# A change to a kernel

A Trainium2 kernel in Tile. Each change is traced through the code before it is run; then its result is given, and at the end why.

## The inputs

From the reference program:

~~~python
D_MODEL = 1024
BATCH = 1
SEQ = 512
DEPTH = 2
N_A = DEPTH // 2
N_B = DEPTH - N_A
MIX_W = D_MODEL
MEM_W = D_MODEL
IN_W = MIX_W + MEM_W
POOL_WINDOWS = (2, 4, 8, 16)
N_POOL = len(POOL_WINDOWS)
POOL_C = MIX_W // N_POOL
DIFF_HEADS = 4
DIFF_HD = 128
DIFF_VD = 2 * DIFF_HD
Q_BLOCK = 128
SUBLN_EPS = 1e-5
ROPE_THETA = 500000.0
ROT_DIM = DIFF_HD // 4
N_MEM = 256
MEM_HEADS = 4
MEM_HD = MEM_W // MEM_HEADS
D_FF = ((8 * D_MODEL // 3 + 255) // 256) * 256
NORM_EPS = 1e-6
kernel_name = "yoco_pool_diffattn_memory_block"
_drawn_inputs = setup_inputs
def setup_inputs(seed: int = 0) -> dict:
    key = jax.random.key(seed)
    ks = jax.random.split(key, 24)
    f32 = jnp.float32
    def nrm(k, shape, fan_in):
        return jax.random.normal(k, shape, f32) * (fan_in ** -0.5)
    def gain(k, shape):
        return 1.0 + 0.02 * jax.random.normal(k, shape, f32)
    return {
        "x": jax.random.normal(ks[0], (BATCH, SEQ, D_MODEL), f32),
        "mem": jax.random.normal(ks[1], (BATCH, N_MEM, D_MODEL), f32),
        "w_in": nrm(ks[2], (DEPTH, D_MODEL, IN_W), D_MODEL),
        "w_out": nrm(ks[3], (DEPTH, IN_W, D_MODEL), IN_W),
        "g_mix": gain(ks[4], (DEPTH, D_MODEL)),
        "g_ffn": gain(ks[5], (DEPTH, D_MODEL)),
        "w_gate": nrm(ks[6], (DEPTH, D_MODEL, D_FF), D_MODEL),
        "w_up": nrm(ks[7], (DEPTH, D_MODEL, D_FF), D_MODEL),
        "w_down": nrm(ks[8], (DEPTH, D_FF, D_MODEL), D_FF),
        "g_mem": gain(ks[9], (DEPTH, D_MODEL)),
        "w_mem_kv": nrm(ks[10], (DEPTH, D_MODEL, 2 * MEM_W), D_MODEL),
        "pool_w": nrm(ks[11], (N_A, N_POOL, POOL_C, POOL_C), POOL_C),
        "pool_scale": 1.0 + 0.1 * jax.random.normal(ks[12], (N_A, MIX_W), f32),
        "g_kv": gain(ks[13], (D_MODEL,)),
        "w_kv": nrm(ks[14], (D_MODEL, DIFF_HEADS * 2 * DIFF_HD + DIFF_HEADS * DIFF_VD), D_MODEL),
        "lam_q1": 0.1 * jax.random.normal(ks[15], (N_B, DIFF_HD), f32),
        "lam_k1": 0.1 * jax.random.normal(ks[16], (N_B, DIFF_HD), f32),
        "lam_q2": 0.1 * jax.random.normal(ks[17], (N_B, DIFF_HD), f32),
        "lam_k2": 0.1 * jax.random.normal(ks[18], (N_B, DIFF_HD), f32),
        "g_subln": gain(ks[19], (N_B, DIFF_VD)),
        "g_final": gain(ks[20], (D_MODEL,)),
    }
def setup_inputs(seed=0):
    import zlib
    import numpy as np
    out = dict(_drawn_inputs(seed))
    spreads = {}
    factors = {'g_mix': 3.506,
     'g_ffn': 2.816,
     'g_mem': 8.0,
     'g_kv': 4.97,
     'g_subln': 8.0,
     'g_final': 2.945}
    for name, (base, spread) in spreads.items():
        noise = np.random.default_rng([zlib.crc32(name.encode()), seed]).standard_normal(out[name].shape)
        drawn = base * np.exp(spread * noise) if base else spread * noise
        out[name] = __import__('jax').numpy.asarray(drawn.astype(out[name].dtype))
    for name, factor in factors.items():
        out[name] = (out[name] * factor).astype(out[name].dtype)
    return out
~~~

## The kernel

This version passes the check below.

~~~python
import math
from contextlib import ExitStack
import concourse.bass as bass
import concourse.tile as tile
from concourse import mybir
from concourse._compat import with_exitstack
F32 = mybir.dt.float32
F32R = mybir.dt.float32r
BF16 = mybir.dt.bfloat16
I32 = mybir.dt.int32
AF = mybir.ActivationFunctionType
ALU = mybir.AluOpType
AX = mybir.AxisListType
P = 128
D = 1024
S = 512
NM = 256
DFF = 2816
KD = D // P
KF = DFF // P
NT = S // P
HEADS = 4
HD = 128
WINDOWS = (2, 4, 8, 16)
NORM_EPS = 1e-6
SUBLN_EPS = 1e-5
LAMBDA_INIT = 0.8 - 0.6 * math.exp(-0.3 * 1)
G_MIX, G_FFN, G_MEM, G_KV, G_FINAL, G_POOL, G_SUB = 0, 16, 32, 48, 56, 64, 72
N_GAIN = 74
N_ACT = 54
N_TMP = 9
N_WR = 3
N_WH = 3
AHEAD = 2
R_SM = 5.0
R_T = 2.2
R_DP = 5.5
R_DS = 3.2
R_N = 2.7
R_X = 1.0
R_ROPE = 7.5
class Pace:
    def __init__(self):
        self.now, self.due = 0.0, {}
    def at(self, event, delay=0.0):
        self.due[event] = self.now + delay
    def when(self, ready):
        return ready if isinstance(ready, float) else self.due.get(ready, math.inf)
    def run(self, tasks):
        tasks = [[t, self.now] for t in tasks]
        while tasks:
            task = next((t for t in tasks if self.when(t[1]) <= self.now), None)
            if task is None:
                self.now = min(self.when(t[1]) for t in tasks)
                assert self.now < math.inf
                continue
            task[1] = self.now
            step = next(task[0], None)
            if step is None:
                tasks.remove(task)
            elif step[0] == "pe":
                self.now += step[1]
                task[1] = self.now
            elif step[0] == "rest":
                task[1] = self.now + step[1]
            elif step[0] == "need":
                task[1] = step[1]
            else:
                tasks.insert(0, [step[1], self.now])
@with_exitstack
def trunk(ctx, tc, xT, memT, w_in, w_out, w_out1, w_gate, w_up, w_down, w_mk, w_mv, pool_w, w_k, w_v,
          gains, lams, c_ident, c_mask, c_rope, c_cnt, out):
    nc = tc.nc
    V, A = nc.vector, nc.scalar
    pace = Pace()
    const = ctx.enter_context(tc.tile_pool(name="const", bufs=1))
    res = ctx.enter_context(tc.tile_pool(name="res", bufs=1))
    act = ctx.enter_context(tc.tile_pool(name="act", bufs=N_ACT))
    big = ctx.enter_context(tc.tile_pool(name="big", bufs=2))
    wr = ctx.enter_context(tc.tile_pool(name="wr", bufs=N_WR))
    wh = ctx.enter_context(tc.tile_pool(name="wh", bufs=N_WH))
    wl = ctx.enter_context(tc.tile_pool(name="wl", bufs=N_WH))
    tmp = ctx.enter_context(tc.tile_pool(name="tmp", bufs=N_TMP))
    sml = ctx.enter_context(tc.tile_pool(name="sml", bufs=8))
    st = ctx.enter_context(tc.tile_pool(name="st", bufs=2))
    ps_mm = ctx.enter_context(tc.tile_pool(name="ps_mm", bufs=4, space=bass.MemoryType.PSUM))
    ps_sc = ctx.enter_context(tc.tile_pool(name="ps_sc", bufs=2, space=bass.MemoryType.PSUM))
    ps_tr = ctx.enter_context(tc.tile_pool(name="ps_tr", bufs=2, space=bass.MemoryType.PSUM))
    def at(name="a"):
        return act.tile([P, S], F32R, tag="a", name=name)
    def bt(name="b"):
        return big.tile([P, 4, S], F32R, tag="b", name=name)
    def tt(name="t"):
        return tmp.tile([P, S], F32, tag="t", name=name)
    def mmps(name="mm"):
        return ps_mm.tile([P, S], F32, tag="mm", name=name)
    def trps(name="tr"):
        return ps_tr.tile([P, S], F32, tag="tr", name=name)
    def small(n, name):
        return sml.tile([P, n], F32, tag=f"s{n}", name=name)
    f = lambda ap: ap.bitcast(F32)
    def mm(ps, l, r, start, stop):
        tc.keep_in_program_order(nc.tensor.matmul(ps, lhsT=l, rhs=r, start=start, stop=stop))
    def tr(out, in_):
        tc.keep_in_program_order(nc.tensor.transpose(out=out, in_=in_, identity=ident))
    def group(ps, terms, first=True, last=True):
        n = len(terms)
        for i, (l, r) in enumerate(terms):
            mm(ps, l, r, first and i == 0, last and i == n - 1)
            if i % 6 == 5 or i == n - 1:
                yield "pe", (i % 6 + 1) * r.shape[-1] / 2370
    def three(whi, wlo, xhi, xlo):
        return [(whi, xhi), (whi, xlo), (wlo, xhi)]
    def split(src, hi, lo, scale=None):
        if scale is None:
            A.copy(out=hi, in_=src)
            V.tensor_tensor(out=lo, in0=src, in1=f(hi), op=ALU.subtract)
        else:
            A.activation(out=hi, in_=src, func=AF.Copy, scale=scale)
            V.scalar_tensor_tensor(out=lo, in0=src, scalar=scale, in1=f(hi), op0=ALU.mult, op1=ALU.subtract)
    plan, loaded, used = [], [], [0]
    def load_w(src, kt, cols, pieces=1):
        raw = wr.tile([P, kt, cols], F32, tag="w", name="raw")
        hi = wh.tile([P, kt, cols], F32R, tag="w", name="whi")
        lo = wl.tile([P, kt, cols], F32R, tag="w", name="wlo")
        n = kt // pieces
        for i in range(pieces):
            s = slice(i * n, (i + 1) * n)
            nc.sync.dma_start(out=raw[:, s, :], in_=src[:, s, :])
            split(raw[:, s, :], hi[:, s, :], lo[:, s, :])
        return hi, lo
    def load_to(n):
        while len(loaded) < min(n, len(plan)):
            loaded.append(load_w(*plan[len(loaded)]))
    def weights():
        used[0] += 1
        load_to(used[0] + AHEAD)
        return loaded[used[0] - 1]
    def unit(loads, go, need=None):
        plan.extend(loads)
        return go, need
    def stream(units):
        for go, need in units:
            if need is not None:
                yield "need", need
            yield from go()
    g_sb = const.tile([P, N_GAIN], F32, name="g_sb")
    nc.scalar.dma_start(out=g_sb, in_=gains)
    def gain(base, k):
        return g_sb[:, base + k:base + k + 1]
    h = [res.tile([P, S], F32, tag=f"h{k}", name=f"h{k}") for k in range(KD)]
    ident = const.tile([P, P], F32, name="ident")
    ident_b = const.tile([P, P], BF16, name="ident_b")
    ones_d = const.tile([P, 2], F32, name="ones_d")
    V.memset(ones_d, 1.0 / D)
    ones_s = const.tile([P, 2], F32, name="ones_s")
    V.memset(ones_s, 1.0 / 256)
    A.copy(out=small(2, "warm"), in_=ones_s)
    class Sums:
        def __init__(self, n=S):
            self.n, self.first, self.acc = n, None, None
        def add(self, t):
            sq = tt("sq")[:, :self.n]
            A.activation(out=sq, in_=t, func=AF.Square)
            if self.first is None:
                self.first = sq
            elif self.acc is None:
                self.acc = tt("acc")[:, :self.n]
                V.tensor_tensor(out=self.acc, in0=self.first, in1=sq, op=ALU.add)
            else:
                V.tensor_tensor(out=self.acc, in0=self.acc, in1=sq, op=ALU.add)
    def columns(acc, n, ones, eps, name, more=None):
        ps = trps("ps_st")
        for i in range(n):
            mm(ps[:, 2 * i:2 * i + 2], acc[:, i * P:(i + 1) * P], ones, True, True)
        v, t = small(n, "var"), small(n, "nt")
        y = sml.tile([P, n], F32, tag=f"r{n}", name=name)
        if more is None:
            V.tensor_scalar_add(v, ps[:, 0:2 * n:2], eps)
        else:
            V.tensor_tensor(out=v, in0=ps[:, 0:2 * n:2], in1=more, op=ALU.add)
        V.tensor_scalar(out=y.bitcast(I32), in0=v.bitcast(I32), scalar1=-0.5, scalar2=float(0x5F3759DF),
                        op0=ALU.mult, op1=ALU.add)
        for _ in range(3):
            V.tensor_tensor(out=t, in0=v, in1=y, op=ALU.mult)
            V.scalar_tensor_tensor(out=t, in0=t, scalar=-0.5, in1=y, op0=ALU.mult, op1=ALU.mult)
            V.scalar_tensor_tensor(out=y, in0=t, scalar=1.5, in1=y, op0=ALU.add, op1=ALU.mult)
        return y
    def rows(cols, n):
        ps = trps("ps_row")
        for i in range(n):
            tr(ps[:, i * P:(i + 1) * P], cols[:, i:i + 1].broadcast_to([P, P]))
        return ps[:, :n * P]
    def norm_rows(sums, n, rest, event, dst, cols=None):
        yield "rest", rest
        y = columns(sums.acc, n, ones_d, NORM_EPS, "rc")
        if cols is not None:
            V.tensor_copy(out=cols, in_=y)
        yield "pe", 0.1
        yield "rest", R_N
        A.copy(out=dst, in_=rows(y, n))
        pace.at(event, 1.0)
        yield "pe", 0.4
    class Norm:
        def __init__(self, base):
            self.base, self.xs, self.sums = base, ([], []), Sums()
        def __call__(self, k):
            x_split(self.base, k, self.xs)
            self.sums.add(h[k])
    def x_split(base, k, xs):
        a, b = at(f"xh{k}"), at(f"xl{k}")
        split(h[k], a, b, gain(base, k))
        xs[0].append(a)
        xs[1].append(b)
    def tile_of(src, kt=KD, pieces=1):
        return [(src[:, ks:min(ks + KD, kt), :], min(KD, kt - ks), P, pieces) for ks in range(0, kt, KD)]
    def proj(ps, xs, kt=KD):
        for ks in range(0, kt, KD):
            n = min(KD, kt - ks)
            whi, wlo = weights()
            terms = []
            for k in range(n):
                terms += three(whi[:, k, :], wlo[:, k, :], xs[0][ks + k], xs[1][ks + k])
            yield from group(ps, terms, ks == 0, ks + n == kt)
    m_row = const.tile([P, NM], F32, name="m_row")
    m_col = const.tile([P, NM // P], F32, name="m_col")
    mem_x, mem_k, mem_v, mem_q = {}, {}, {}, {}
    mo = {0: [], 1: []}
    def mem_load(j):
        t = tt("memraw")
        nc.sync.dma_start(out=t.rearrange("p (k m) -> p k m", k=2), in_=memT[:, 2 * j:2 * j + 2, :])
        return t
    def mem_split(l, j, raw, ms):
        a, b = at("mh"), at("ml")
        for i in range(2):
            sl = slice(i * NM, (i + 1) * NM)
            split(raw[:, sl], a[:, sl], b[:, sl], gain(G_MEM + 8 * l, 2 * j + i))
            ms[0].append(a[:, sl])
            ms[1].append(b[:, sl])
    def mem_keys(l, n, need=None, pieces=1):
        def go():
            kh, kl = at("mkh"), at("mkl")
            pss = []
            for i in range(2):
                ps = mmps("mk")
                yield from proj(ps[:, :NM], mem_x[l])
                pss.append(ps)
            yield "need", "m_row"
            for i, ps in enumerate(pss):
                sl = slice(i * NM, (i + 1) * NM)
                t = tt("mk32")
                V.tensor_tensor(out=t[:, :NM], in0=ps[:, :NM], in1=m_row, op=ALU.mult)
                split(t[:, :NM], kh[:, sl], kl[:, sl])
            mem_k[l, n] = kh, kl
            pace.at(("mk", l, n), 2.5)
        return unit(tile_of(w_mk[l, 2 * n], pieces=pieces) + tile_of(w_mk[l, 2 * n + 1]), go, need)
    def token_major(src, xs, nt, cols, store, event, need=None):
        def go():
            w = [weights() for _ in range(2)]
            x, out = xs(), []
            for t2 in range(nt // 2):
                ps = mmps("v")
                a, b = at("vh"), at("vl")
                for m in range(2):
                    t = 2 * t2 + m
                    tk = slice(t * P, (t + 1) * P)
                    o = slice(m * 256, (m + 1) * 256)
                    terms = []
                    for k in range(KD):
                        whi, wlo = w[k // 4]
                        terms += three(x[0][k][:, tk], x[1][k][:, tk], whi[:, k % 4, :], wlo[:, k % 4, :])
                    yield from group(ps[:, o], terms)
                for m in range(2):
                    t = 2 * t2 + m
                    o = slice(m * 256, (m + 1) * 256)
                    split(ps[:, o], a[:, o], b[:, o], cols[:, t:t + 1])
                out.append((a, b))
            store[event[1:]] = out
            pace.at(event, 2.0)
        return unit([(src[c], 4, 256) for c in range(2)], go, need)
    def mem_values(l, n):
        return token_major(w_mv[l, n], lambda: mem_x[l], 2, m_col, mem_v, ("mv", l, n))
    def mem_queries(l, n, xs, need=None):
        def go():
            mem_q[l, n] = []
            for i in range(2):
                ps = mmps("mq")
                yield from proj(ps, xs())
                a, b = at("mqh"), at("mql")
                split(ps, a, b)
                mem_q[l, n].append((a, b))
            pace.at(("mq", l, n), 2.0)
        return unit(tile_of(w_in[l, KD + 2 * n]) + tile_of(w_in[l, KD + 2 * n + 1]), go, need)
    def mem_chain(l, scales):
        for n in range(HEADS):
            yield "need", ("mk", l, n)
            yield "need", ("mq", l, n)
            pos, neg = scales()
            kh, kl = mem_k[l, n]
            q = mem_q[l, n]
            probs = []
            for pair in range(NT // 2):
                ps = ps_sc.tile([P, 2, NM], F32, tag="sc", name="msc")
                for j in range(2):
                    sl = slice((2 * pair + j) * P, (2 * pair + j + 1) * P)
                    terms = []
                    for i in range(2):
                        kk = slice(i * NM, (i + 1) * NM)
                        terms += three(q[i][0][:, sl], q[i][1][:, sl], kh[:, kk], kl[:, kk])
                    yield from group(ps[:, j, :], terms)
                c = slice(2 * pair, 2 * pair + 2)
                mx, sm = small(2, "mx"), small(2, "sm")
                V.tensor_reduce(out=mx, in_=ps, axis=AX.X, op=ALU.max)
                V.tensor_tensor(out=mx, in0=mx, in1=neg[:, c], op=ALU.mult)
                p = tt("mp").rearrange("p (j m) -> p j m", j=2)
                for j in range(2):
                    A.activation(out=p[:, j, :], in_=ps[:, j, :], func=AF.Exp, bias=mx[:, j:j + 1],
                                 scale=pos[:, 2 * pair + j:2 * pair + j + 1], accum_out=sm[:, j:j + 1])
                V.reciprocal(out=sm, in_=sm)
                for j in range(2):
                    V.tensor_scalar_mul(p[:, j, :], p[:, j, :], sm[:, j:j + 1])
                probs.append(p)
            pace.at(("ms", l, n))
            t = bt("mpt")
            for pair, p in enumerate(probs):
                yield "rest", (R_SM, 1.0)[pair]
                ps = trps("mtr").rearrange("p (m j t) -> p m j t", m=2, j=2)
                for m in range(2):
                    for j in range(2):
                        tr(ps[:, m, j, :], p[:, j, m * P:(m + 1) * P])
                yield "pe", 0.5
                sl = slice(pair * NM, (pair + 1) * NM)
                split(ps.rearrange("p m j t -> p m (j t)"), t[:, 0:2, sl], t[:, 2:4, sl])
            yield "rest", R_T
            yield "need", ("mv", l, n)
            (vh, vl), = mem_v[l, n]
            for i in range(2):
                ps = mmps("mo")
                terms = []
                for m in range(2):
                    sl = slice(m * 256 + i * P, m * 256 + (i + 1) * P)
                    terms += three(vh[:, sl], vl[:, sl], t[:, m, :], t[:, 2 + m, :])
                yield from group(ps, terms)
                a, b = at("moh"), at("mol")
                split(ps, a, b)
                mo[l].append((a, b))
            pace.at(("mo", l, n), 2.0)
    def out_half(src, tiles, need=None, after=None):
        def one(j):
            def go():
                t = tiles()
                ps = mmps("wo")
                yield from proj(ps, ([a for a, _ in t], [b for _, b in t]))
                V.tensor_tensor(out=h[j], in0=ps, in1=h[j], op=ALU.add)
                if after is not None:
                    after(j)
            return unit(tile_of(src[j]), go, need)
        return [one(j) for j in range(KD)]
    def out_quarter(src, tiles, need=None, after=None):
        def two(jj):
            def go():
                t = tiles()
                whi, wlo = weights()
                for i in range(2):
                    j = 2 * jj + i
                    ps = mmps("wo")
                    sl = slice(i * P, (i + 1) * P)
                    terms = []
                    for k in range(4):
                        terms += three(whi[:, k, sl], wlo[:, k, sl], *t[k])
                    yield from group(ps, terms)
                    V.tensor_tensor(out=h[j], in0=ps, in1=h[j], op=ALU.add)
                    if after is not None:
                        after(j)
            return unit([(src[jj], 4, 256)], go, need)
        return [two(jj) for jj in range(KD // 2)]
    def ffn_up(l, norm, rb, hid):
        stock = []
        def one(j):
            def go():
                if j == 0:
                    big_h, big_l = bt("hidh"), bt("hidl")
                    for i in range(4):
                        stock.append((big_h[:, i, :], big_l[:, i, :]))
                pg, pu = mmps("gate"), mmps("up")
                yield from proj(pg, norm.xs)
                if j > 0:
                    t1 = gate(pg)
                yield from proj(pu, norm.xs)
                if j == 0:
                    yield "need", ("rbf", l)
                    t1 = gate(pg)
                t2 = tt("t2")
                V.tensor_tensor(out=t2, in0=pu, in1=rb[l], op=ALU.mult)
                V.tensor_tensor(out=t2, in0=t1, in1=t2, op=ALU.mult)
                a, b = stock[j] if j < 4 else (at("hh"), at("hl"))
                split(t2, a, b)
                hid[0].append(a)
                hid[1].append(b)
            return unit(tile_of(w_gate[l, j]) + tile_of(w_up[l, j]), go)
        def gate(pg):
            t1 = tt("t1")
            V.tensor_tensor(out=t1, in0=pg, in1=rb[l], op=ALU.mult)
            A.activation(out=t1, in_=t1, func=AF.Silu)
            return t1
        return [one(j) for j in range(KF)]
    def ffn_down(l, hid, after, n_tiles=KD):
        def one(j):
            def go():
                ps = mmps("down")
                yield from proj(ps, hid, KF)
                V.tensor_tensor(out=h[j], in0=ps, in1=h[j], op=ALU.add)
                after(j)
            return unit(tile_of(w_down[l, j], KF), go)
        return [one(j) for j in range(n_tiles)]
    mix0 = {}
    zs = {}
    cnt = const.tile([P, 16], F32, name="cnt")
    def pool_in(g):
        w = WINDOWS[g]
        def go():
            pss = []
            if g == order[0]:
                yield "need", "x"
            for i in range(2):
                ps = mmps("z")
                yield from proj(ps, norm0.xs)
                pss.append(ps)
            yield "need", "rb0"
            zs[g] = []
            for ps in pss:
                u = tt("u")
                V.tensor_tensor(out=u, in0=ps, in1=rb0, op=ALU.mult)
                s, d = u, 1
                while d < w:
                    n = tt("win")
                    V.tensor_tensor(out=n[:, d:], in0=s[:, d:], in1=s[:, :S - d], op=ALU.add)
                    A.copy(out=n[:, :d], in_=s[:, :d])
                    s, d = n, 2 * d
                o = tt("pooled")
                V.scalar_tensor_tensor(out=o[:, w:], in0=s[:, w:], scalar=1.0 / w, in1=u[:, w:],
                                       op0=ALU.mult, op1=ALU.subtract)
                V.tensor_tensor(out=o[:, :w], in0=s[:, :w], in1=cnt[:, :w], op=ALU.mult)
                V.tensor_tensor(out=o[:, :w], in0=o[:, :w], in1=u[:, :w], op=ALU.subtract)
                a, b = at("ph"), at("pl")
                split(o, a, b)
                zs[g].append((a, b))
            pace.at(("z", g), 5.0)
        return unit(tile_of(w_in[0, 2 * g]) + tile_of(w_in[0, 2 * g + 1]), go)
    def pool_out(g):
        def go():
            whi, wlo = weights()
            mix0[g] = []
            for e in range(2):
                ps = mmps("py")
                sl = slice(e * P, (e + 1) * P)
                terms = []
                for c in range(2):
                    terms += three(whi[:, c, sl], wlo[:, c, sl], *zs[g][c])
                yield from group(ps, terms)
                a, b = at("mixh"), at("mixl")
                split(ps, a, b, gain(G_POOL, 2 * g + e))
                mix0[g].append((a, b))
        return unit([(pool_w[g], 2, 2 * P)], go, ("z", g))
    diff_q, diff_k, diff_v = {}, {}, {}
    mix1 = []
    rope = const.tile([64, 2, S], F32, name="rope")
    swap = [(i + 16) % 32 for i in range(32)]
    scale = HD ** -0.5
    def roped(srcs, rb=None):
        ts = []
        for ps in srcs:
            t = tt("r32")
            if rb is None:
                A.copy(out=t, in_=ps)
            else:
                V.tensor_tensor(out=t, in0=ps, in1=rb, op=ALU.mult)
            ts.append(t)
        g, r = tt("rg"), tt("rs")
        A.copy(out=g[:32, :], in_=ts[0][:32, :])
        A.copy(out=g[32:64, :], in_=ts[1][32:64, :])
        V.stream_shuffle(out=r[:64, :], in_=g[:64, :], mask=swap)
        V.tensor_tensor(out=r[:64, :], in0=r[:64, :], in1=rope[:, 1, :], op=ALU.mult)
        V.tensor_tensor(out=g[:64, :], in0=g[:64, :], in1=rope[:, 0, :], op=ALU.mult)
        out = []
        for c, t in enumerate(ts):
            sl = slice(32 * c, 32 * c + 32)
            V.tensor_tensor(out=t[sl, :], in0=g[sl, :], in1=r[sl, :], op=ALU.add)
            a, b = at("rh"), at("rl")
            split(t, a, b)
            out.append((a, b))
        return out
    def diff_qk(src, n, xs, store, event, rb=None, need=None):
        def go():
            pss = []
            for c in range(2):
                ps = mmps("qk")
                yield from proj(ps, xs())
                pss.append(ps)
            store[n] = roped(pss, rb)
            pace.at((event, n), R_ROPE)
        return unit(tile_of(src[2 * n]) + tile_of(src[2 * n + 1]), go, need)
    def diff_values(n):
        return token_major(w_v[n], lambda: xk, NT, rc1, diff_v, ("dv", n))
    def diff_scores(n, probs, s0):
        yield "need", ("dk", n)
        yield "need", ("dq", n)
        for i in range(NT):
            w_ = (i + 1) * P
            w = max(w_, 256)
            qs = slice(i * P, (i + 1) * P)
            mx, s1 = small(2, "dmx"), small(1, "s1")
            pr = []
            for c in range(2):
                ps = ps_sc.tile([P, S], F32, tag="sc", name="dsc")
                (qh, ql), (kh, kl) = diff_q[n][c], diff_k[n][c]
                for z, (l_, r_) in enumerate(three(qh[:, qs], ql[:, qs], kh[:, :w], kl[:, :w])):
                    mm(ps[:, :w], l_, r_, z == 0, False)
                mm(ps[:, i * P:w_], ident_b, mask_b, False, True)
                yield "pe", 3 * w / 2370 + 0.06
                V.tensor_reduce(out=mx[:, c:c + 1], in_=ps[:, :w_], axis=AX.X, op=ALU.max)
                V.tensor_tensor(out=mx[:, c:c + 1], in0=mx[:, c:c + 1], in1=neg1[:, 1, i:i + 1], op=ALU.mult)
                p = tt("dp")
                A.activation(out=p[:, :w_], in_=ps[:, :w_], func=AF.Exp, bias=mx[:, c:c + 1],
                             scale=pos1[:, 1, i:i + 1], accum_out=s0[:, i:i + 1] if c == 0 else s1)
                pr.append(p)
            V.reciprocal(out=s1, in_=s1)
            V.scalar_tensor_tensor(out=s1, in0=s1, scalar=neg_lam, in1=s0[:, i:i + 1], op0=ALU.mult, op1=ALU.mult)
            V.scalar_tensor_tensor(out=pr[0][:, :w_], in0=pr[1][:, :w_], scalar=s1, in1=pr[0][:, :w_],
                                   op0=ALU.mult, op1=ALU.add)
            probs.append(pr[0])
            pace.at(("dp", n, i), R_DP)
            if i == 0:
                pace.at(("ds", n))
            yield "rest", R_DS
    def diff_chain():
        for n in range(HEADS):
            s0, probs = small(NT, "s0"), []
            yield "spawn", diff_scores(n, probs, s0)
            yield "need", ("ds", n)
            ah, al = bt("ath"), bt("atl")
            V.memset(f(ah[:, 3, 256:384]), 0.0)
            V.memset(f(al[:, 3, 256:384]), 0.0)
            for i in range(NT):
                yield "need", ("dp", n, i)
                ps = trps("dtr").rearrange("p (j t) -> p j t", j=NT)
                for j in range(i + 1):
                    tr(ps[:, j, :], probs[i][:, j * P:(j + 1) * P])
                yield "pe", 0.11 * (i + 1)
                sl = slice(i * P, (i + 1) * P)
                split(ps[:, :i + 1, :], ah[:, :i + 1, sl], al[:, :i + 1, sl])
            yield "rest", R_T
            yield "need", ("dv", n)
            v = diff_v[n,]
            o32, sq = [], []
            for e in range(2):
                ps = mmps("do")
                for j in range(NT):
                    lo_ = min(j * P, 256)
                    vh, vl = v[j // 2]
                    col = slice((j % 2) * 256 + e * P, (j % 2) * 256 + (e + 1) * P)
                    yield from group(ps[:, lo_:], three(vh[:, col], vl[:, col], ah[:, j, lo_:], al[:, j, lo_:]),
                                     j == 0, j == NT - 1)
                o = tt("o32")
                A.copy(out=o, in_=ps)
                s = tt("osq")
                A.activation(out=s, in_=o, func=AF.Square)
                o32.append(o)
                sq.append(s)
            V.tensor_tensor(out=sq[0], in0=sq[0], in1=sq[1], op=ALU.add)
            yield "spawn", sub_norm(n, o32, sq[0], s0)
    def sub_norm(n, o32, acc, s0):
        yield "rest", 3.0
        e0 = small(NT, "e0")
        V.scalar_tensor_tensor(out=e0, in0=s0, scalar=SUBLN_EPS, in1=s0, op0=ALU.mult, op1=ALU.mult)
        y = columns(acc, NT, ones_s, None, "rco", more=e0)
        yield "pe", 0.1
        yield "rest", R_N
        ro = rows(y, NT)
        yield "pe", 0.4
        for e in range(2):
            V.scalar_tensor_tensor(out=o32[e], in0=o32[e], scalar=g_sub[:, e:e + 1], in1=ro, op0=ALU.mult, op1=ALU.mult)
            a, b = at("dh"), at("dl")
            split(o32[e], a, b)
            mix1.append((a, b))
        pace.at(("mix", n), 3.0)
    norm0, norm1, xk = Norm(G_MIX), Norm(G_MIX + 8), ([], [])
    norm_f = [Norm(G_FFN), Norm(G_FFN + 8)]
    rbf = {}
    hids = [([], []), ([], [])]
    half = [Sums(NM) for _ in range(2)]
    rb0 = st.tile([P, S], F32, tag="rb", name="rb0")
    x0, x1 = lambda: norm0.xs, lambda: norm1.xs
    order = (3, 2, 1, 0)
    first = [mem_keys(0, 0, pieces=2), mem_keys(0, 1), mem_values(0, 0), pool_in(3)]
    for i in range(1, 4):
        first += [pool_in(order[i]), pool_out(order[i - 1])]
    first += [mem_queries(0, 0, x0), pool_out(order[3]), mem_values(0, 1)]
    for n in range(1, HEADS):
        if n > 1:
            first += [mem_keys(0, n, ("ms", 0, n - 1))]
        first += [mem_queries(0, n, x0, ("ms", 0, n - 1))]
        if n > 1:
            first += [mem_values(0, n)]
    first += out_half(w_out[0], lambda: [t for g in range(4) for t in mix0[g]])
    first += out_half(w_out[1], lambda: mo[0], ("mo", 0, 3), norm_f[0])
    feed0 = ffn_up(0, norm_f[0], rbf, hids[0]) + ffn_down(0, hids[0], norm1)
    rc1 = const.tile([P, NT], F32, name="rc1")
    rb1 = st.tile([P, S], F32, tag="rb", name="rb1")
    def resplit():
        yield "need", ("dq", 3)
        for k in range(KD):
            x_split(G_KV, k, xk)
            yield "rest", R_X
        pace.at("xk")
    second = [mem_queries(1, 0, x1), mem_keys(1, 0), mem_values(1, 0), diff_qk(w_in[1], 0, x1, diff_q, "dq")]
    for n in (1, 2):
        second += [mem_keys(1, n, ("ms", 1, n - 1)), mem_queries(1, n, x1), mem_values(1, n),
                   diff_qk(w_in[1], n, x1, diff_q, "dq")]
    second += [mem_queries(1, 3, x1, ("ms", 1, 2)), diff_qk(w_in[1], 3, x1, diff_q, "dq"),
               mem_keys(1, 3), mem_values(1, 3),
               diff_qk(w_k, 0, lambda: xk, diff_k, "dk", rb1, "xk"), diff_values(0)]
    second += out_half(w_out[2], lambda: mo[1], ("mo", 1, 3))
    for n in range(1, HEADS):
        second += [diff_qk(w_k, n, lambda: xk, diff_k, "dk", rb1, ("ds", n - 1)), diff_values(n)]
    second += out_quarter(w_out1[0], lambda: mix1[:4], ("mix", 1))
    second += out_quarter(w_out1[1], lambda: mix1[4:], ("mix", 3), norm_f[1])
    def after(j):
        for i in range(2):
            half[i].add(h[j][:, i * NM:(i + 1) * NM])
    def finish(i, y):
        sl = slice(i * NM, (i + 1) * NM)
        rf = rows(y, NM // P)
        for kk in range(KD // 2):
            o = tt("out").rearrange("p (k m) -> p k m", k=2)
            for c in range(2):
                k = 2 * kk + c
                V.scalar_tensor_tensor(out=o[:, c, :], in0=h[k][:, sl], scalar=gain(G_FINAL, k), in1=rf,
                                       op0=ALU.mult, op1=ALU.mult)
            nc.sync.dma_start(out=out[:, 2 * kk:2 * kk + 2, sl], in_=o)
    def final(i):
        yield "rest", 2.5
        y = columns(half[i].acc, NM // P, ones_d, NORM_EPS, "rf")
        yield "pe", 0.1
        yield "rest", R_N
        finish(i, y)
    def last_tile():
        w = [weights() for _ in range(3)]
        terms = []
        for k in range(KF):
            whi, wlo = w[k // KD]
            terms += three(whi[:, k % KD, :], wlo[:, k % KD, :], hids[1][0][k], hids[1][1][k])
        for i in range(2):
            sl = slice(i * NM, (i + 1) * NM)
            ps = mmps("down")
            yield from group(ps[:, :NM], [(l_, r_[:, sl]) for l_, r_ in terms])
            V.tensor_tensor(out=h[KD - 1][:, sl], in0=ps[:, :NM], in1=h[KD - 1][:, sl], op=ALU.add)
            half[i].add(h[KD - 1][:, sl])
            yield "spawn", final(i)
    feed1 = ffn_up(1, norm_f[1], rbf, hids[1]) + ffn_down(1, hids[1], after, KD - 1)
    feed1 += [unit(tile_of(w_down[1, KD - 1], KF), last_tile)]
    raw, ms0 = [], ([], [])
    for j in range(KD // 2):
        raw.append(mem_load(j))
        mem_split(0, j, raw[j], ms0)
        if j == 0:
            load_to(1)
    mem_x[0] = ms0
    load_to(2)
    nc.sync.dma_start(out=ident, in_=c_ident)
    m_sums = Sums(NM)
    for k in range(KD):
        m_sums.add(raw[k // 2][:, (k % 2) * NM:(k % 2 + 1) * NM])
    def x_in():
        for k in range(KD):
            if k in (0, 4):
                load_to(3 + k // 4)
            nc.sync.dma_start(out=h[k], in_=xT[:, k, :])
        yield "need", "m_row"
        load_to(5)
        for k in range(KD):
            x_split(G_MIX, k, norm0.xs)
        pace.at("x")
        load_to(6)
        for k in range(KD):
            norm0.sums.add(h[k])
        pace.at("xx")
        yield "spawn", norm_rows(norm0.sums, NT, 7.0, "rb0", rb0, rc0)
    nc.sync.dma_start(out=cnt, in_=c_cnt)
    lam_in = tt("lam_in").rearrange("p (a b) -> p a b", a=4)
    nc.sync.dma_start(out=lam_in, in_=lams.broadcast_to([P, 4, HD]))
    nc.sync.dma_start(out=rope, in_=c_rope)
    mask32 = tt("mask32")
    nc.sync.dma_start(out=mask32[:, :P], in_=c_mask)
    mask_b = const.tile([P, P], BF16, name="mask_b")
    rc0 = const.tile([P, NT], F32, name="rc0")
    pos0, neg0 = const.tile([P, NT], F32, name="pos0"), const.tile([P, NT], F32, name="neg0")
    def scales0():
        V.tensor_scalar_mul(pos0, rc0, 1.0 / 16)
        V.tensor_scalar_mul(neg0, rc0, -1.0 / 16)
        return pos0, neg0
    V.tensor_copy(out=ident_b, in_=ident)
    V.tensor_copy(out=mask_b, in_=mask32[:, :P])
    lp = tt("lp")[:, :2 * HD].rearrange("p (a b) -> p a b", a=2)
    V.tensor_tensor(out=lp, in0=lam_in[:, 0:4:2, :], in1=lam_in[:, 1:4:2, :], op=ALU.mult)
    ls = const.tile([P, 2], F32, name="ls")
    V.tensor_reduce(out=ls, in_=lp, axis=AX.X, op=ALU.add)
    A.activation(out=ls, in_=ls, func=AF.Exp)
    neg_lam = const.tile([P, 1], F32, name="neg_lam")
    V.scalar_tensor_tensor(out=neg_lam, in0=ls[:, 1:2], scalar=-LAMBDA_INIT, in1=ls[:, 0:1], op0=ALU.add, op1=ALU.subtract)
    g_sub = const.tile([P, 2], F32, name="g_sub")
    V.tensor_scalar_mul(g_sub, g_sb[:, G_SUB:G_SUB + 2], 1.0 - LAMBDA_INIT)
    pace.run([norm_rows(m_sums, NM // P, 7.0, "m_row", m_row, m_col), x_in(),
              mem_chain(0, scales0), stream(first)])
    rbf[0] = st.tile([P, S], F32, tag="rb", name="rbf0")
    pace.run([norm_rows(norm_f[0].sums, NT, 4.0, ("rbf", 0), rbf[0]), stream(feed0)])
    mem_x[1] = [], []
    for j in range(KD // 2):
        mem_split(1, j, mem_load(j), mem_x[1])
    pos1 = const.tile([P, 2, NT], F32, name="pos1")
    neg1 = const.tile([P, 2, NT], F32, name="neg1")
    made = []
    def scales1():
        if not made:
            for i, s in enumerate((1.0 / 16, scale)):
                V.tensor_scalar_mul(pos1[:, i, :], rc1, s)
                V.tensor_scalar_mul(neg1[:, i, :], rc1, -s)
            made.append(1)
        return pos1[:, 0, :], neg1[:, 0, :]
    pace.run([norm_rows(norm1.sums, NT, 4.0, "rb1", rb1, rc1), mem_chain(1, scales1), diff_chain(), resplit(), stream(second)])
    rbf[1] = st.tile([P, S], F32, tag="rb", name="rbf1")
    pace.run([norm_rows(norm_f[1].sums, NT, 4.0, ("rbf", 1), rbf[1]), stream(feed1)])
def _constants():
    import numpy as np
    ident = np.eye(P, dtype=np.float32)
    mask = np.where(np.arange(P)[None, :] <= np.arange(P)[:, None], 0.0, -1e30).astype(np.float32)
    rot = HD // 4
    inv = np.power(np.float32(500000.0), -np.arange(0, rot, 2, dtype=np.float32) / np.float32(rot)).astype(np.float32)
    ang = (np.arange(S, dtype=np.float32)[:, None] * inv[None, :]).astype(np.float32)
    c, s = np.cos(ang).T, np.sin(ang).T
    rope = np.stack([np.concatenate([c, c] * 2), np.concatenate([-s, s] * 2)], axis=1).astype(np.float32)
    cnt = np.broadcast_to((1.0 / np.arange(1, 17)).astype(np.float32), (P, 16))
    return {"c_ident": ident, "c_mask": mask, "c_rope": rope, "c_cnt": cnt}
def _laid_out(i):
    import numpy as np
    a = {k: np.asarray(v) for k, v in i.items()}
    def feature(x):
        return x.T.reshape(-1, P, x.shape[0]).transpose(1, 0, 2)
    def blocks(w, cols=P):
        *lead, k, n = w.shape
        w = w.reshape(*lead, k // P, P, n // cols, cols)
        m = len(lead)
        return w.transpose(*range(m), m + 2, m + 1, m, m + 3)
    def wide(w, kt, cols):
        *lead, k, n = w.shape
        m = len(lead)
        w = w.reshape(*lead, k // (kt * P), kt, P, n // cols, cols)
        return w.transpose(*range(m), m + 3, m, m + 2, m + 1, m + 4)
    def moved(w):
        w = w.reshape(w.shape[0], HEADS, 2, 4, HD // 4)
        return np.concatenate([w[:, :, :1], w[:, :, 1:, [1, 0, 2, 3]]], axis=2).reshape(w.shape[0], -1)
    w_in = np.stack([a["w_in"][0], np.concatenate([moved(a["w_in"][1][:, :D]), a["w_in"][1][:, D:]], axis=1)])
    w_out = a["w_out"].reshape(2, 2, D, D)
    g = np.concatenate(
        [a[n].reshape(-1, P).T for n in ("g_mix", "g_ffn", "g_mem", "g_kv", "g_final", "pool_scale", "g_subln")], axis=1
    )
    return {
        "xT": feature(a["x"][0]),
        "memT": feature(a["mem"][0]),
        "w_in": blocks(w_in),
        "w_out": blocks(np.stack([w_out[0, 0], w_out[0, 1], w_out[1, 1]])),
        "w_out1": wide(w_out[1, 0], 4, 2 * P).swapaxes(0, 1),
        "w_gate": blocks(a["w_gate"]),
        "w_up": blocks(a["w_up"]),
        "w_down": blocks(a["w_down"]),
        "w_mk": blocks(a["w_mem_kv"][:, :, :D]),
        "w_mv": wide(a["w_mem_kv"][:, :, D:], 4, 2 * P),
        "pool_w": a["pool_w"][0].reshape(4, 2, P, 2 * P).transpose(0, 2, 1, 3),
        "w_k": blocks(moved(a["w_kv"][:, :D])),
        "w_v": wide(a["w_kv"][:, D:], 4, 2 * P),
        "gains": g,
        "lams": np.stack([a[n][0] for n in ("lam_q1", "lam_k1", "lam_q2", "lam_k2")])[None],
    }
def kernel(**inputs):
    import numpy as _np
    import concourse.bacc as _bacc
    from concourse.bass_utils import run_bass_kernel_spmd as _run
    nc = _bacc.Bacc("TRN2", target_bir_lowering=False, num_devices=1)
    arrays, args = {}, []
    for name, v in {**_laid_out(inputs), **_constants()}.items():
        v = _np.ascontiguousarray(v)
        arrays[f"in_{name}"] = v
        args.append(nc.dram_tensor(f"in_{name}", v.shape, mybir.dt.from_np(v.dtype), kind="ExternalInput").ap())
    out = nc.dram_tensor("out_0", (P, KD, S), F32, kind="ExternalOutput").ap()
    with tile.TileContext(nc) as tc:
        trunk(tc, *args, out)
    r = _run(nc, [arrays], core_ids=[0])
    got = _np.asarray(r.results[0]["out_0"])
    return _np.ascontiguousarray(got.transpose(2, 1, 0).reshape(1, S, D))
~~~

## The check

Each version is built for the chip and then run in the instruction-level simulator with its race detector on. The run must end, and the outputs must be finite and agree with the reference within bounds. A version can fail by a data race, a semaphore race, a deadlock, NaN or inf, wrong values, a read of memory that it has not written, or a refusal by the build. The simulator fills memory that was never written with NaN and refuses most reads of bytes that still belong to an earlier tile. Tile gives a tile its slot at its first write; tiles of one tag take their slots in the order in which the code first writes them, while other ready work may be reordered; a deadlock over slots is found when the kernel is built.

## Change 1, to the kernel above

~~~diff
--- before.py
+++ after.py
@@ -39,6 +39,11 @@
 R_N = 2.7
 R_X = 1.0
 R_ROPE = 7.5
+R_M = 9.0
+R_F = 1.6
+R_Q = 4.0
+R_K = 1.2
+R_0 = 3.0
 class Pace:
     def __init__(self):
         self.now, self.due = 0.0, {}
@@ -197,7 +202,7 @@
         if cols is not None:
             V.tensor_copy(out=cols, in_=y)
         yield "pe", 0.1
-        yield "rest", R_N
+        yield "rest", 4.0
         A.copy(out=dst, in_=rows(y, n))
         pace.at(event, 1.0)
         yield "pe", 0.4
@@ -242,9 +247,11 @@
             kh, kl = at("mkh"), at("mkl")
             pss = []
             for i in range(2):
-                ps = mmps("mk")
+                ps = mmps("mk") if l or n else ps_sc.tile([P, S], F32, tag="sc", name="mk")
                 yield from proj(ps[:, :NM], mem_x[l])
                 pss.append(ps)
+            yield "spawn", leave(pss, kh, kl)
+        def leave(pss, kh, kl):
             yield "need", "m_row"
             for i, ps in enumerate(pss):
                 sl = slice(i * NM, (i + 1) * NM)
@@ -254,7 +261,7 @@
             mem_k[l, n] = kh, kl
             pace.at(("mk", l, n), 2.5)
         return unit(tile_of(w_mk[l, 2 * n], pieces=pieces) + tile_of(w_mk[l, 2 * n + 1]), go, need)
-    def token_major(src, xs, nt, cols, store, event, need=None):
+    def token_major(src, xs, nt, cols, store, event, after):
         def go():
             w = [weights() for _ in range(2)]
             x, out = xs(), []
@@ -270,16 +277,21 @@
                         whi, wlo = w[k // 4]
                         terms += three(x[0][k][:, tk], x[1][k][:, tk], whi[:, k % 4, :], wlo[:, k % 4, :])
                     yield from group(ps[:, o], terms)
-                for m in range(2):
-                    t = 2 * t2 + m
-                    o = slice(m * 256, (m + 1) * 256)
-                    split(ps[:, o], a[:, o], b[:, o], cols[:, t:t + 1])
                 out.append((a, b))
-            store[event[1:]] = out
-            pace.at(event, 2.0)
-        return unit([(src[c], 4, 256) for c in range(2)], go, need)
+                yield "spawn", leave(ps, t2, out)
+        def leave(ps, t2, out):
+            yield "need", after
+            a, b = out[t2]
+            for m in range(2):
+                t = 2 * t2 + m
+                o = slice(m * 256, (m + 1) * 256)
+                split(ps[:, o], a[:, o], b[:, o], cols[:, t:t + 1])
+            if t2 == nt // 2 - 1:
+                store[event[1:]] = out
+                pace.at(event, 2.0)
+        return unit([(src[c], 4, 256) for c in range(2)], go)
     def mem_values(l, n):
-        return token_major(w_mv[l, n], lambda: mem_x[l], 2, m_col, mem_v, ("mv", l, n))
+        return token_major(w_mv[l, n], lambda: mem_x[l], 2, m_col, mem_v, ("mv", l, n), "m_row")
     def mem_queries(l, n, xs, need=None):
         def go():
             mem_q[l, n] = []
@@ -384,25 +396,24 @@
                         stock.append((big_h[:, i, :], big_l[:, i, :]))
                 pg, pu = mmps("gate"), mmps("up")
                 yield from proj(pg, norm.xs)
-                if j > 0:
-                    t1 = gate(pg)
+                t1 = tt("t1")
+                yield "spawn", gate(pg, t1)
                 yield from proj(pu, norm.xs)
-                if j == 0:
-                    yield "need", ("rbf", l)
-                    t1 = gate(pg)
+                a, b = stock[j] if j < 4 else (at("hh"), at("hl"))
+                hid[0].append(a)
+                hid[1].append(b)
+                yield "spawn", leave(pu, t1, a, b)
+            def leave(pu, t1, a, b):
+                yield "need", ("rbf", l)
                 t2 = tt("t2")
                 V.tensor_tensor(out=t2, in0=pu, in1=rb[l], op=ALU.mult)
                 V.tensor_tensor(out=t2, in0=t1, in1=t2, op=ALU.mult)
-                a, b = stock[j] if j < 4 else (at("hh"), at("hl"))
                 split(t2, a, b)
-                hid[0].append(a)
-                hid[1].append(b)
             return unit(tile_of(w_gate[l, j]) + tile_of(w_up[l, j]), go)
-        def gate(pg):
-            t1 = tt("t1")
+        def gate(pg, t1):
+            yield "need", ("rbf", l)
             V.tensor_tensor(out=t1, in0=pg, in1=rb[l], op=ALU.mult)
             A.activation(out=t1, in_=t1, func=AF.Silu)
-            return t1
         return [one(j) for j in range(KF)]
     def ffn_down(l, hid, after, n_tiles=KD):
         def one(j):
@@ -426,6 +437,8 @@
                 ps = mmps("z")
                 yield from proj(ps, norm0.xs)
                 pss.append(ps)
+            yield "spawn", leave(pss)
+        def leave(pss):
             yield "need", "rb0"
             zs[g] = []
             for ps in pss:
@@ -501,7 +514,7 @@
             pace.at((event, n), R_ROPE)
         return unit(tile_of(src[2 * n]) + tile_of(src[2 * n + 1]), go, need)
     def diff_values(n):
-        return token_major(w_v[n], lambda: xk, NT, rc1, diff_v, ("dv", n))
+        return token_major(w_v[n], lambda: xk, NT, rc1, diff_v, ("dv", n), "rb1")
     def diff_scores(n, probs, s0):
         yield "need", ("dk", n)
         yield "need", ("dq", n)
@@ -596,12 +609,9 @@
     for i in range(1, 4):
         first += [pool_in(order[i]), pool_out(order[i - 1])]
     first += [mem_queries(0, 0, x0), pool_out(order[3]), mem_values(0, 1)]
-    for n in range(1, HEADS):
-        if n > 1:
-            first += [mem_keys(0, n, ("ms", 0, n - 1))]
-        first += [mem_queries(0, n, x0, ("ms", 0, n - 1))]
-        if n > 1:
-            first += [mem_values(0, n)]
+    first += [mem_queries(0, 1, x0, ("ms", 0, 0)), mem_keys(0, 2),
+              mem_queries(0, 2, x0, ("ms", 0, 1)), mem_values(0, 2), mem_keys(0, 3),
+              mem_queries(0, 3, x0, ("ms", 0, 2)), mem_values(0, 3)]
     first += out_half(w_out[0], lambda: [t for g in range(4) for t in mix0[g]])
     first += out_half(w_out[1], lambda: mo[0], ("mo", 0, 3), norm_f[0])
     feed0 = ffn_up(0, norm_f[0], rbf, hids[0]) + ffn_down(0, hids[0], norm1)
@@ -631,15 +641,12 @@
     def finish(i, y):
         sl = slice(i * NM, (i + 1) * NM)
         rf = rows(y, NM // P)
-        for kk in range(KD // 2):
-            o = tt("out").rearrange("p (k m) -> p k m", k=2)
-            for c in range(2):
-                k = 2 * kk + c
-                V.scalar_tensor_tensor(out=o[:, c, :], in0=h[k][:, sl], scalar=gain(G_FINAL, k), in1=rf,
-                                       op0=ALU.mult, op1=ALU.mult)
-            nc.sync.dma_start(out=out[:, 2 * kk:2 * kk + 2, sl], in_=o)
+        for k in range(KD):
+            o = tt("out")[:, :NM]
+            V.scalar_tensor_tensor(out=o, in0=h[k][:, sl], scalar=gain(G_FINAL, k), in1=rf, op0=ALU.mult, op1=ALU.mult)
+            nc.sync.dma_start(out=out[:, k, sl], in_=o)
     def final(i):
-        yield "rest", 2.5
+        yield "rest", R_F
         y = columns(half[i].acc, NM // P, ones_d, NORM_EPS, "rf")
         yield "pe", 0.1
         yield "rest", R_N
@@ -669,49 +676,48 @@
     load_to(2)
     nc.sync.dma_start(out=ident, in_=c_ident)
     m_sums = Sums(NM)
-    for k in range(KD):
-        m_sums.add(raw[k // 2][:, (k % 2) * NM:(k % 2 + 1) * NM])
+    mask_b = const.tile([P, P], BF16, name="mask_b")
+    neg_lam = const.tile([P, 1], F32, name="neg_lam")
+    g_sub = const.tile([P, 2], F32, name="g_sub")
     def x_in():
         for k in range(KD):
             if k in (0, 4):
                 load_to(3 + k // 4)
             nc.sync.dma_start(out=h[k], in_=xT[:, k, :])
-        yield "need", "m_row"
-        load_to(5)
-        for k in range(KD):
             x_split(G_MIX, k, norm0.xs)
         pace.at("x")
         load_to(6)
+        nc.sync.dma_start(out=cnt, in_=c_cnt)
+        for k in range(KD):
+            m_sums.add(raw[k // 2][:, (k % 2) * NM:(k % 2 + 1) * NM])
+        yield "spawn", norm_rows(m_sums, NM // P, R_M, "m_row", m_row, m_col)
+        yield "rest", R_Q
         for k in range(KD):
             norm0.sums.add(h[k])
-        pace.at("xx")
-        yield "spawn", norm_rows(norm0.sums, NT, 7.0, "rb0", rb0, rc0)
-    nc.sync.dma_start(out=cnt, in_=c_cnt)
-    lam_in = tt("lam_in").rearrange("p (a b) -> p a b", a=4)
-    nc.sync.dma_start(out=lam_in, in_=lams.broadcast_to([P, 4, HD]))
-    nc.sync.dma_start(out=rope, in_=c_rope)
-    mask32 = tt("mask32")
-    nc.sync.dma_start(out=mask32[:, :P], in_=c_mask)
-    mask_b = const.tile([P, P], BF16, name="mask_b")
+            yield "rest", R_K
+        yield "spawn", norm_rows(norm0.sums, NT, R_0, "rb0", rb0, rc0)
+        yield "rest", 20.0
+        lam_in = tt("lam_in").rearrange("p (a b) -> p a b", a=4)
+        nc.sync.dma_start(out=lam_in, in_=lams.broadcast_to([P, 4, HD]))
+        nc.sync.dma_start(out=rope, in_=c_rope)
+        mask32 = tt("mask32")
+        nc.sync.dma_start(out=mask32[:, :P], in_=c_mask)
+        V.tensor_copy(out=ident_b, in_=ident)
+        V.tensor_copy(out=mask_b, in_=mask32[:, :P])
+        lp = tt("lp")[:, :2 * HD].rearrange("p (a b) -> p a b", a=2)
+        V.tensor_tensor(out=lp, in0=lam_in[:, 0:4:2, :], in1=lam_in[:, 1:4:2, :], op=ALU.mult)
+        ls = const.tile([P, 2], F32, name="ls")
+        V.tensor_reduce(out=ls, in_=lp, axis=AX.X, op=ALU.add)
+        A.activation(out=ls, in_=ls, func=AF.Exp)
+        V.scalar_tensor_tensor(out=neg_lam, in0=ls[:, 1:2], scalar=-LAMBDA_INIT, in1=ls[:, 0:1], op0=ALU.add, op1=ALU.subtract)
+        V.tensor_scalar_mul(g_sub, g_sb[:, G_SUB:G_SUB + 2], 1.0 - LAMBDA_INIT)
     rc0 = const.tile([P, NT], F32, name="rc0")
     pos0, neg0 = const.tile([P, NT], F32, name="pos0"), const.tile([P, NT], F32, name="neg0")
     def scales0():
         V.tensor_scalar_mul(pos0, rc0, 1.0 / 16)
         V.tensor_scalar_mul(neg0, rc0, -1.0 / 16)
         return pos0, neg0
-    V.tensor_copy(out=ident_b, in_=ident)
-    V.tensor_copy(out=mask_b, in_=mask32[:, :P])
-    lp = tt("lp")[:, :2 * HD].rearrange("p (a b) -> p a b", a=2)
-    V.tensor_tensor(out=lp, in0=lam_in[:, 0:4:2, :], in1=lam_in[:, 1:4:2, :], op=ALU.mult)
-    ls = const.tile([P, 2], F32, name="ls")
-    V.tensor_reduce(out=ls, in_=lp, axis=AX.X, op=ALU.add)
-    A.activation(out=ls, in_=ls, func=AF.Exp)
-    neg_lam = const.tile([P, 1], F32, name="neg_lam")
-    V.scalar_tensor_tensor(out=neg_lam, in0=ls[:, 1:2], scalar=-LAMBDA_INIT, in1=ls[:, 0:1], op0=ALU.add, op1=ALU.subtract)
-    g_sub = const.tile([P, 2], F32, name="g_sub")
-    V.tensor_scalar_mul(g_sub, g_sb[:, G_SUB:G_SUB + 2], 1.0 - LAMBDA_INIT)
-    pace.run([norm_rows(m_sums, NM // P, 7.0, "m_row", m_row, m_col), x_in(),
-              mem_chain(0, scales0), stream(first)])
+    pace.run([x_in(), mem_chain(0, scales0), stream(first)])
     rbf[0] = st.tile([P, S], F32, tag="rb", name="rbf0")
     pace.run([norm_rows(norm_f[0].sums, NT, 4.0, ("rbf", 0), rbf[0]), stream(feed0)])
     mem_x[1] = [], []
~~~

### Trace

1. Hunks in order.
 - New R_ constants, and the `norm_rows` rest becomes 4.0 (emission times only).
 - `mem_keys`: (0,0) takes its two accumulators from `ps_sc` (tag sc, 2 slots). Evacuation moves to a spawned `leave`.
 - `token_major`: splits move to `leave`, gated by event `after`.
 - `ffn_up`: `gate` and `leave` are spawned, and `hid` is filled before the write.
 - `pool_in`: spawned `leave`.
 - `first`: `mem_keys(0,2)` and `(0,3)` lose their needs.
 - `finish`: one [P,256] tile and one DMA per k.
 - `x_in`: x splits at once, `load_to(6)` early, m_sums inside, lambda and mask setup after a 20.0 rest.

2. Does `spawn` keep order? `run` does `tasks.insert(0, [step[1], self.now])`, so the child is considered before its parent continues. A child whose event is due emits its instructions at the old inline position. Only children with a future event move: m_row in phase one, rbf in the FFNs.

3. PE order is fixed by `tc.keep_in_program_order`. Could a matmul needing a PSUM slot precede the columns or rows matmuls that its release needs? Pace by hand:
 - At 0, `x_in` emits everything up to the spawn. `norm_rows(m_sums)` rests to 9.0 and `x_in` to 4.0.
 - Key projections at N=256 are 24 matmuls, 2.59 each. `mem_keys(0,0)` ends at 5.2 on both sc slots.
 - `mem_keys(0,1)` takes mm tiles 1 and 2. Columns for m_row are emitted near 9.1, and this unit ends near 10.5.
 - `mem_values(0,0)` takes mm tile 3. Rows are emitted near 13.2, m_row is due near 14.3, and the unit ends near 16.
 - `pool_in(3)`: first z is mm tile 4, for 5.2. Second z is tile 5, from about 21, and needs the slot of tile 1.
 Tile 1's reader was emitted near 14.5, after the rows, so nothing upstream of it sits behind tile 5 on PE.

4. rb0: `x_in` adds eight squares from 4.0 at 1.2 each and reaches 13.6. R_0 gives columns at 16.6, rows near 20.8, event near 21.8. `pool_in(3)` finishes near 27, so its `leave` runs immediately and z tiles are drained before `pool_in(2)` needs more slots. The sc slots are drained at m_row, and `mem_chain` asks for sc only after `("mk",0,0)`.

5. `load_to(6)` now emits splits of weights 4 and 5 before any matmul, with three wh/wl slots. Is there a cycle even if ACT kept program order? Split 5 waits for the matmuls on weight 2, i.e. the first projection of `mem_keys(0,1)`, ended near 7.8. The m_sums squares follow that split, and their columns matmul is emitted near 9.1, after those matmuls. Weights 0 to 2 need only ms0 and their own splits, emitted earlier. Weight DMAs wait on raw slots that earlier splits release. The x loads behind weight 3 wait only on split 0. No loop forms.

6. tmp, 9 slots. Four memraw tiles, `first`, second sq and acc are 7; each raw is last read by its squares, so later squares find slots. Across yields live m acc and norm0 acc, later two `mp` tiles. The lambda block holds lam_in, mask32 and lp without a yield. It fits.

7. act, 54 slots, with the changed memory heads. Let T end `mem_queries(0,0)`.
 - Standing: ms0 8, norm0.xs 16, mix0 16, total 40.
 - `pool_out(0)`: before its four mix tiles there are 24+12, z 4, mk0/mk1 4, mv0 2, mq0 4 = 50; with them 54.
 - `mem_keys(0,2)` has no need now. Its `leave` comes after 5.2 of PE work, while chain 1 scores start 2.0 after mq1 and have priority. So mq1 and mk1 are read first: 40 + mo0 4 + mv1 2 + mk2 2 = 48.
 - `mem_keys(0,3)`: 40 + mo0/mo1 8 + mv2 2 + mk3 2 = 52. First mo2 pair makes 54. The second pair is split after the last matmuls reading mv2, so it takes mv2's slots: 54.

8. Then `mem_queries(0,3)`: 40 + mo 12 + mk3 2 = 54, and its first pair wants two more. Can a slot come free without that pair? The split of the first `ps` waits; the second `proj(ps, xs())` needs only norm0.xs, a prepared weight and another mm slot, and none reads mq3. After it norm0.xs gives back 16 slots. At most this accumulator and the next are parked in four mm slots, and PE order is not reversed. It is a delay, not a cycle. `mem_values(0,3)` then releases ms0.

9. FFN: could j=2's gate PSUM wait on rbf? Four mm slots hold j=0 and j=1. Columns come at 4.0, rows near 8.2, rbf near 9.3, while j=2 starts after 20 of PE time. `hid` gets names early, but `ffn_down` starts after the 22 units, each `leave` having been emitted by then. `t1` is written by `gate` before `leave` reads it: both share `("rbf", l)`. For j=0 at rbf, only gate 0 is pending, since `leave` 0 is spawned near 10.4.

10. Names and first writes.
 - `cnt` is loaded before any pool `leave`.
 - `ident` is loaded before pace.
 - `rc0` is written in columns before `scales0`, and `m_col` before event m_row.
 - `neg_lam`, `g_sub`, `mask_b`, `ident_b` and rope are written near 33.6, and `pace.run` drains `x_in` before phase three reads them.
 - `"m_row"` stays in `due`, so layer 1 uses proceed. `diff_values` waits on "rb1", whose columns wrote `rc1`.
 - Event `"xx"` has no waiter in the printed code.

11. Operands: moved V ops have at most one PSUM input (`ps`, `pg` or `pu`), within the Trainium skill's PSUM page limit of one PSUM tensor input for VectorE. `finish` writes [P,256] to `out[:, k, sl]`, the same shape; all eight k for both halves cover the output. h[7]'s half i is updated before `final(i)`, and the other half is disjoint.

12. Weighing: values are the same arithmetic throughout, and no unwritten read appeared. The riskiest new access is z's fifth mm tile beside the delayed m_row evacuation; `yield "spawn", norm_rows(m_sums, NM // P, R_M, ...)` with R_M = 9.0 puts the needed PE work ahead of it. Second is the full act pool at mq3, closed by the independent second projection. The forecast is a pass, the residual risk being a slot deadlock.

Verdict before the run: it passes the check (chance of passing: 85 in 100).

### Result

The version read memory that it had not written, or went out of bounds.

~~~text
RuntimeError: Attempt to read data for sbuf tensor t1_2622 (id: 437) accessed memory that's potentially conflicting with
  - sq_2292 (line 99, id: 384)
~~~

## Trying a fix

The message's reader is `t1_2622` (id 437); its bytes still belong to `sq_2292` (line 99, id 384). So `leave` read `t1` before `gate` wrote it. Step 9 dates `("rbf", l)` too early. Counted from the FFN's start, six-matmul chunks cost 1.30: columns come at 5.18, the rest ends at 9.28, but rows are emitted at 10.47, making the event due at 11.47. `leave` 0 spawns at 10.87, so both tasks wait. `tasks.insert(0, ...)` puts `leave` ahead of `gate`; at 12.17 it runs first. Spawning `leave` allows this; the 4.0 rest exposes it. A repair must order `leave` after `gate`: a per-tile event does so at any timing, unlike a shorter rest. Both layers share this code; other paired leaves exchange no tile.

~~~diff
--- before.py
+++ after.py
@@ -398,5 +398,5 @@
                 yield from proj(pg, norm.xs)
                 t1 = tt("t1")
-                yield "spawn", gate(pg, t1)
+                yield "spawn", gate(pg, t1, j)
                 yield from proj(pu, norm.xs)
                 a, b = stock[j] if j < 4 else (at("hh"), at("hl"))
@@ -405,5 +405,5 @@
                 yield "spawn", leave(pu, t1, a, b)
             def leave(pu, t1, a, b):
-                yield "need", ("rbf", l)
+                yield "need", ("t1", l, j)
                 t2 = tt("t2")
                 V.tensor_tensor(out=t2, in0=pu, in1=rb[l], op=ALU.mult)
@@ -411,8 +411,9 @@
                 split(t2, a, b)
             return unit(tile_of(w_gate[l, j]) + tile_of(w_up[l, j]), go)
-        def gate(pg, t1):
+        def gate(pg, t1, j):
             yield "need", ("rbf", l)
             V.tensor_tensor(out=t1, in0=pg, in1=rb[l], op=ALU.mult)
             A.activation(out=t1, in_=t1, func=AF.Silu)
+            pace.at(("t1", l, j))
         return [one(j) for j in range(KF)]
     def ffn_down(l, hid, after, n_tiles=KD):
~~~

`leave` j becomes runnable only once `gate` j has emitted its multiply and Silu, and `gate` still waits for rbf, so both inputs are written. The keys differ by layer and tile, and every `gate` posts its own, so no task starves. For j above 0 both still run inline. No tile is added; j=0 is drained before j=2 needs its PSUM slots. The remaining risk is a fault in layer 1 or the final stores that this stop hid. Chance of passing: 89 in 100.

The patched version passed the check.

The run confirms that waiting for `("t1", l, j)` removes the early read; the patched version was not run on a chip. The patch cures the fault and gives up no spawn, since `leave` needed `t1` anyway. Not proven alone: the other hunks. A latent place is `token_major`: two leaves pending on "rb1" would run last first and post `event` before the older one has split its tiles, though `event` is due only 2.0 after that posting and "rb1" is due long before these leaves are spawned.

## Why change 1 failed

The deciding rule is in the code: `run` takes the first ready task and `tasks.insert(0, ...)` puts the newest child in front, so one shared event does not order two pending children. Before the change the stream waited for rbf itself and called `gate(pg)` inline. A chip would likely multiply stale squares into the first hidden tile, since `gate` writes `t1` only afterwards and nothing reads the Silu result (not run).

The trace in hindsight. Step 9 failed: "`t1` is written by `gate` before `leave` reads it: both share `("rbf", l)`". A shared event was taken as an order. Step 2 had quoted `tasks.insert(0, [step[1], self.now])` but compared only child with parent, never two pending children, which that line serves last in, first out.

Step 9 also gave columns "at 4.0", rows "near 8.2" and rbf "near 9.3", ignoring that a due task waits for the running chunk to end. Its claim that only gate 0 is pending at rbf is therefore false. Steps 3, 4 and 10 carry the same slip in their times. By whole chunks the m_row rows come at 13.7 and m_row at 14.7, `x_in` leaves its squares at 15.4 and not 13.6, the rb0 columns, rows and event fall at 18.6, 23.9 and 24.9, and the lambda block cannot be emitted before 35.4. `pool_in(3)` still ends at 26.9, after rb0, so that step 4's conclusion about its `leave` holds.

The `norm_rows` rest of 4.0 mattered: with the earlier R_N of 2.7, rows would come at 9.17 and rbf at 10.17, before `leave` is spawned. Step 1 dismissed that change as "emission times only". Step 12's "no unwritten read appeared" rested on step 9 and is false too.

To carry over. When a change turns inline code into spawned tasks that wait on one event, check the order in which the scheduler serves tasks pending together, and walk the clock in whole chunks to see whether producer and consumer can both be pending.
